# A change to a kernel

A Trainium2 kernel in Tile. Each change is traced through the code before it is run; then its result is given, and at the end why.

## The inputs

From the reference program:

~~~python
D_MODEL = 2048
BATCH = 1
SEQ = 512
DEPTH = 2
N_MIXERS = 2
N_RET_LAYERS = (DEPTH + 1) // 2
N_MLA_LAYERS = DEPTH // 2
EPS = 1e-6
ROPE_BASE = 10000.0
BLOCK = 128
RET_HEADS = 8
RET_DK = D_MODEL // RET_HEADS
RET_DV = 2 * RET_DK
RET_WIDTH = RET_HEADS * RET_DV
RET_QK = RET_HEADS * RET_DK
RET_IN = 2 * RET_QK + 2 * RET_WIDTH
MLA_HEADS = 16
MLA_NOPE = 128
MLA_ROPE = 64
MLA_V = 128
MLA_Q_RANK = 512
MLA_KV_RANK = 512
MLA_WIDTH = MLA_HEADS * MLA_V
MLA_IN = MLA_Q_RANK + MLA_KV_RANK + MLA_ROPE + MLA_WIDTH
kernel_name = "hybrid_retention_mla_adaln"
_drawn_inputs = setup_inputs
def setup_inputs(seed: int = 0) -> dict:
    key = jax.random.key(seed)
    ks = jax.random.split(key, 18)
    def w(k, shape, fan_in, gain=1.0):
        return jax.random.normal(k, shape, jnp.float32) * (gain * fan_in ** -0.5)
    def gain(k, shape):
        return 1.0 + 0.05 * jax.random.normal(k, shape, jnp.float32)
    x = jax.random.normal(ks[0], (BATCH, SEQ, D_MODEL), jnp.float32)
    c = jax.random.normal(ks[1], (BATCH, D_MODEL), jnp.float32)
    start = jax.random.randint(ks[2], (BATCH, 1), 0, 1024, dtype=jnp.int32)
    positions = start + jnp.arange(SEQ, dtype=jnp.int32)[None, :]
    return {
        "x": x,
        "c": c,
        "positions": positions,
        "ada_w": w(ks[3], (DEPTH, D_MODEL, 3 * D_MODEL), D_MODEL, 0.5),
        "ada_b": 0.01 * jax.random.normal(ks[4], (DEPTH, 3 * D_MODEL), jnp.float32),
        "norm_g": gain(ks[5], (DEPTH, D_MODEL)),
        "ret_w_in": w(ks[6], (N_RET_LAYERS, D_MODEL, RET_IN), D_MODEL),
        "ret_gn_g": gain(ks[7], (N_RET_LAYERS, RET_WIDTH)),
        "ret_w_out": w(ks[8], (N_RET_LAYERS, RET_WIDTH, D_MODEL), RET_WIDTH),
        "mla_w_in": w(ks[9], (N_MLA_LAYERS, D_MODEL, MLA_IN), D_MODEL),
        "mla_q_norm_g": gain(ks[10], (N_MLA_LAYERS, MLA_Q_RANK)),
        "mla_w_uq": w(ks[11], (N_MLA_LAYERS, MLA_Q_RANK, MLA_HEADS * (MLA_NOPE + MLA_ROPE)), MLA_Q_RANK),
        "mla_kv_norm_g": gain(ks[12], (N_MLA_LAYERS, MLA_KV_RANK)),
        "mla_w_ukv": w(ks[13], (N_MLA_LAYERS, MLA_KV_RANK, MLA_HEADS * (MLA_NOPE + MLA_V)), MLA_KV_RANK),
        "mla_w_out": w(ks[14], (N_MLA_LAYERS, MLA_WIDTH, D_MODEL), MLA_WIDTH),
        "final_norm_g": gain(ks[15], (D_MODEL,)),
    }
def setup_inputs(seed=0):
    import zlib
    import numpy as np
    out = dict(_drawn_inputs(seed))
    spreads = {}
    factors = {'ada_b': 5.757,
     'norm_g': 2.897,
     'ret_gn_g': 5.685,
     'mla_q_norm_g': 8.0,
     'mla_kv_norm_g': 8.0}
    for name, (base, spread) in spreads.items():
        noise = np.random.default_rng([zlib.crc32(name.encode()), seed]).standard_normal(out[name].shape)
        drawn = base * np.exp(spread * noise) if base else spread * noise
        out[name] = jnp.asarray(drawn.astype(out[name].dtype))
    for name, factor in factors.items():
        out[name] = (out[name] * factor).astype(out[name].dtype)
    return out
~~~

## The kernel

This version passes the check below. Parts that the changes do not touch are left out, as marked.

~~~python
import math
from contextlib import ExitStack, contextmanager
import concourse.bass as bass
import concourse.tile as tile
from concourse import mybir
from concourse.masks import make_causal_mask, make_identity
from concourse._compat import with_exitstack
F32 = mybir.dt.float32
F32R = mybir.dt.float32r
I32 = mybir.dt.int32
AF = mybir.ActivationFunctionType
ALU = mybir.AluOpType
AX = mybir.AxisListType
P = 128
T = 512
NT = T // P
D = 2048
KD = D // P
EPS = 1e-6
RH = 8
# ... lines 21 to 25 left out
def shape_constants():
# ... lines 27 to 34 left out
    dec = np.where(diff >= 0, gamma[:, None, None] ** np.maximum(diff, 0)[None], 0.0) * 0.0625
    return rot, dec.astype(np.float32)
@with_exitstack
def hybrid_trunk_kernel(
# ... lines 39 to 57 left out
    decay,
    out,
):
    nc = tc.nc
    PE, ACT, DVE, POOL = nc.tensor, nc.scalar, nc.vector, nc.gpsimd
# ... lines 63 to 65 left out
    base = ctx.enter_context(tc.tile_pool(name="base", bufs=1))
    psum = ctx.enter_context(tc.tile_pool(name="psum", bufs=4, space=bass.MemoryType.PSUM))
    dram = ctx.enter_context(tc.tile_pool(name="dram", bufs=1, space=bass.MemoryType.DRAM))
    qk_d = dram.tile([RH * T, T], F32, name="qk_d")
    v_d = dram.tile([RH * T, T], F32, name="v_d")
# ... lines 71 to 76 left out
    def big(name, dt=F32R):
        return base.tile([P, 2, T], dt, tag="big", bufs=16, name=name)
    def k4(name, dt=F32R):
        return base.tile([P, 2, T], dt, tag="k4", bufs=8, name=name)
# ... lines 81 to 84 left out
    def acc(name):
        return psum.tile([P, T], F32, tag="acc", bufs=4, name=name)
    def aux(name):
        return psum.tile([P, T], F32, tag="aux", bufs=4, name=name)
# ... lines 89 to 96 left out
    mhalf = base.tile([P, NT], F32, name="mhalf")
    DVE.memset(mhalf, -0.5)
    rt = base.tile([P, 4], F32, name="rt")
    def rsqrt(src, n, mul, name):
        v = small(f"{name}_v", n)
        DVE.tensor_scalar(out=v, in0=src, scalar1=mul, scalar2=EPS, op0=ALU.mult, op1=ALU.add)
        r = small(f"{name}_r", n)
        POOL.tensor_tensor(out=r, in0=v, in1=mhalf[:, :n], op=ALU.pow)
        return r
    def split(src, hi, lo):
        ACT.copy(hi, src)
        DVE.tensor_sub(lo, src, hi.bitcast(F32))
    def load_w(parts, a, b, name, later=None, where=None):
# ... lines 110 to 112 left out
        where = where or (("whi", 3), ("wlo", 3))
        hi, lo = (
            base.tile([P, a, b], F32R, tag=tag, bufs=n, name=f"{name}_{p}") for p, (tag, n) in zip(("hi", "lo"), where)
        )
        if later is None:
            split(raw, hi, lo)
        else:
            later.append(lambda: split(raw, hi, lo))
# ... lines 121 to 125 left out
    def mm3(o, lhs, rhs, first, last, seeded=False):
        PE.matmul(o, lhs[0], rhs[0], start=first and not seeded, stop=False, skip_group_check=seeded)
        PE.matmul(o, lhs[0], rhs[1], start=False, stop=False, skip_group_check=seeded)
        return PE.matmul(o, lhs[1], rhs[0], start=False, stop=last, skip_group_check=seeded)
    def chunk(units, banks, lhs, rhs, evac, tail=1, order=None, seeded=False):
        nu, nb = len(units), len(banks)
        order = order or range(nb)
        def emit(w, kts, ki, b, first, last):
            mm3(banks[b], lhs(w, ki, kts[ki], b), rhs(w, ki, kts[ki], b), first, last, seeded)
        for ui, (load, kts) in enumerate(units[: nu - tail]):
            w = load()
            steps = [(ki, b) for ki in range(len(kts)) for b in order]
            if ui == 0:
                steps = [(ki, b) for b in order for ki in range(len(kts))]
            for ki, b in steps:
                emit(w, kts, ki, b, ui == 0 and ki == 0, False)
            yield
        ws = [(load(), kts) for load, kts in units[nu - tail :]]
        for b in range(nb):
            for ti, (w, kts) in enumerate(ws):
# ... lines 146 to 149 left out
    def run(gen, n=None, each=None):
        i = 0
        while n is None or i < n:
            if each is not None:
                each(i)
            if next(gen, StopIteration) is StopIteration:
# ... lines 156 to 171 left out
    for r0, n, which, src in (
# ... lines 173 to 179 left out
    ):
        POOL.dma_start(vrows[r0 : r0 + n, which, :], src.rearrange("(r p) -> r p", p=P))
# ... lines 182 to 188 left out
    def modulate(i, ps_shift, ps_scale, k0, n):
        if ps_shift is not None:
            DVE.tensor_add(b_col[i][:, k0 : k0 + n], ps_shift, bias_c[i][:, k0 : k0 + n])
        if ps_scale is not None:
# ... lines 193 to 215 left out
    def rotary_tables(cos, sin, col, signed, name, queue):
# ... lines 217 to 229 left out
        rest, step = 2 * math.pi, 2.0**-9
        for _ in range(4):
            part = math.floor(rest / step) * step
            rest -= part
            step *= 2.0**-12
# ... lines 235 to 266 left out
    first_sets = {
        "qk": (4, lambda w, kt, b: (w_block(w, kt % 2, b), act_row(hT[kt]))),
# ... lines 269 to 274 left out
    def first_load(kind, u):
        cn = 384 if kind == "g" else 512
        tags = (("k4b", 4), ("k4b", 4)) if kind == "g" else (("whi", 3), ("wlo", 3))
        raw = base.tile([P, 2, cn], F32, tag="raw", bufs=3, name=f"{kind}0_{u}_raw")
        c0 = {"v": 4096, "g": 8192}.get(kind)
        for dst, src in qk_parts(0, u) if kind == "qk" else [(whole, rows(w_ret_in, u, 2, c0, cn))]:
            nc.sync.dma_start(dst(raw), src)
        def prepare():
            hl = [base.tile([P, 2, cn], F32R, tag=t, bufs=n, name=f"{kind}0_{u}_{t}{i}") for i, (t, n) in enumerate(tags)]
            split(raw, *hl)
            loaded[kind, u] = hl
        return prepare
# ... lines 287 to 298 left out
    def sum_columns(u, am, rest=()):
        ps = aux(f"mc_{u}")
        terms = [(aw[:, k % 2], cact[:, k : k + 1]) for k, aw in rest] + [(am, crow)]
        nt = len(terms)
        for i, (src, col) in enumerate(terms):
            for c_ in range(4):
                PE.matmul(
# ... lines 306 to 309 left out
    def swap(old, new):
        if old is not None:
            partial[old] = []
            for b, ps in enumerate(banks[old]):
                keep = l0p.tile([P, T], F32, tag="part", bufs=5, name=f"part_{old}_{len(loaded)}_{b}")
                ACT.copy(keep, ps)
                partial[old].append(keep)
        banks[new] = [acc(f"{new}0_{len(loaded)}_{b}") for b in range(4)]
        for b, keep in enumerate(partial.pop(new, ())):
            ACT.copy(banks[new][b], keep)
    def products(kind, kt):
        n, operands = first_sets[kind]
        for late in (False, True):
            for b in range(n):
# ... lines 324 to 327 left out
                for i, j in (low,) if late else passes:
                    PE.matmul(
                        o, lhs[i], rhs[j], start=kt == 0 and i + j == 0, stop=kt == KD - 1 and late, skip_group_check=True
                    )
    A_, V_, T_, S_ = (getattr(mybir.EngineType, e) for e in ("Activation", "DVE", "PE", "SP"))
    @contextmanager
    def behind(*engines):
        with ExitStack() as stack:
            for e in engines:
                ins = next((i for i in reversed(nc.cur_bb.bb.instructions) if i.engine == e), None)
                if ins is not None:
# ... lines 339 to 343 left out
    xs = [[big(f"x_{t}_{j}", F32) for j in range(2)] for t in range(NT)]
    for t in range(NT):
# ... lines 346 to 350 left out
    for i in range(NU):
        first_aw.append(queued(load_shift_scale, 0, i))
    prepares = {("qk", 0): queued(first_load, "qk", 0)}
    ss = [small(f"x_ss_{t}", 2) for t in range(NT)]
    norm = [None] * NT
# ... lines 356 to 381 left out
    xT = [k4(f"xT_{u}", F32) for u in range(NU)]
    def transpose(kt):
        ps = aux(f"xT_ps_{kt}")
        for t in range(NT):
            PE.transpose(
# ... lines 387 to 390 left out
        return lambda: ACT.copy(xT[kt // 2][:, kt % 2, :], ps)
# ... lines 392 to 394 left out
    vps = aux("vps")
    queued(PE.transpose, vps[:, 0:P], vrows[:, 0, :], ident)
    queued(PE.transpose, vps[:, P : 2 * P], vrows[:, 1, :], ident)
# ... lines 398 to 400 left out
    queued(prepares["qk", 0])
    mc = queued(sum_columns, 0, am, [(k, first_aw[k // 2]) for k in range(DIRECT, KD)])
    def make_first(u, mc):
# ... lines 404 to 411 left out
        for kt in (2 * u, 2 * u + 1):
            hT[kt] = big(f"hT_{kt}")
# ... lines 414 to 416 left out
    swap(None, "qk")
    banks["g"] = [aux(f"g0_{b}") for b in range(3)]
    for u in range(NU):
        here, there = ("qk", "v") if u % 2 == 0 else ("v", "qk")
# ... lines 421 to 459 left out
        else:
            for b, ps in enumerate(banks["v"]):
                st = tmp(f"v0_st{b}")
                queued(ACT.copy, st, ps)
                POOL.dma_start(v_d[b * P : (b + 1) * P, :], st)
            queued(swap, None, "qk")
            for _ in tables:
                pass
            for n, t in enumerate(ret_tables):
# ... lines 469 to 473 left out
    qk0, g0 = banks["qk"], banks["g"]
# ... lines 475 to 477 left out
    def keep_rows(ps, dst_d, r0, name, func=AF.Identity, own=None):
        st = lpp.tile([P, T], F32, tag="st", bufs=2, name=name) if own is None else own(name)
        ACT.activation(st, ps, func)
        POOL.dma_start(dst_d[r0 : r0 + P, :], st)
    H = T // 2
    sums = {}
    def sums_tile(n):
        shape = [P, 2, 2, H]
        if n < 8:
            return base.tile(shape, F32R, tag="k4", bufs=8, name=f"sums_{n}")
# ... lines 488 to 503 left out
    def form(n, u, b):
# ... lines 505 to 511 left out
    class Step:
        def __init__(self, load=None, prepare=None, multiply=None, follow=None, rows=0, sums=None, banks_free=False):
            self.units = [(load, prepare)] if load else []
            self.multiply, self.follow = multiply, follow or (lambda: None)
            self.rows, self.sums, self.banks_free = rows, sums, banks_free
            self.beside = {"load": [], "form": [], "multiply": []}
    def plain_steps(nu, kn, parts, cn, name, take, n, lhs, rhs, evac, **kw):
        banks = {}
        def step(u):
            w = {}
            def load():
                w["raw"] = base.tile([P, kn, cn], F32, tag="raw", bufs=3, name=f"{name}_{u}_r")
                for dst, src in parts(u):
                    nc.sync.dma_start(dst(w["raw"]), src)
            def prepare():
                w["hl"] = [
                    base.tile([P, kn, cn], F32R, tag=tag, bufs=3, name=f"{name}_{u}_{tag[1]}") for tag in ("whi", "wlo")
                ]
                split(w["raw"], *w["hl"])
            def multiply():
# ... lines 532 to 534 left out
                order = [(ki, b) for ki in range(kn) for b in range(n)]
                if u in (0, nu - 1):
                    order = [(ki, b) for b in range(n) for ki in range(kn)]
                for ki, b in order:
                    last = u == nu - 1 and ki == kn - 1
                    mm3(banks[b], lhs(w["hl"], ki, u * kn + ki, b), rhs(w["hl"], ki, u * kn + ki, b), u + ki == 0, last)
            def follow():
# ... lines 542 to 544 left out
            return Step(load, prepare, multiply, follow, **{k: v(u) for k, v in kw.items()})
        return [step(u) for u in range(nu)]
# ... lines 547 to 549 left out
    def raw_tile(shape, name):
        turn[0] += 1
        if turn[0] % 2:
            return base.tile(shape, F32, tag="raw", bufs=3, name=f"{name}_r")
        return lpp.tile(shape, F32, tag="own_r", bufs=3, name=f"{name}_r")
    def part_tiles(shape, name):
        turn[1] += 1
        pool, tags, n = (lpp, ("own_h", "own_l"), 1) if turn[1] % 4 == 0 else (base, ("whi", "wlo"), 3)
        return [pool.tile(shape, F32R, tag=tag, bufs=n, name=f"{name}_{tag[-2]}") for tag in tags]
    def seven_steps(h):
        x_, s_, y_, z_, m1, m4, m5 = ([None] * 2 for _ in range(7))
        def block(kt, j):
            return wvg[kt * P : (kt + 1) * P, j, h * T : (h + 1) * T]
        def product(banks, n, u, w, first):
            for b in range(2):
                a = form(n, u, b)
                PE.matmul(banks[b], a[0], w[0], start=first, stop=False, skip_group_check=True)
                PE.matmul(banks[b], a[0], w[1], start=False, stop=False, skip_group_check=True)
                PE.matmul(banks[b], a[1], w[0], start=False, stop=True, skip_group_check=True)
        def put_by(ps, name):
            m = tmp(name)
            ACT.copy(m, ps)
            return m
        def step(second, u):
            n = f"vg{h}_{int(second)}{u}"
            w = {}
            def load():
                e_shape = [P, T] if second else [P, 2, T]
                if second:
                    w["o"], w["e"] = raw_tile([P, 2, T], f"{n}o"), raw_tile(e_shape, f"{n}e")
                    nc.sync.dma_start(w["o"], block(2 * u + 1, slice(0, 2)))
                    nc.sync.dma_start(w["e"], block(2 * u, 1))
                else:
                    w["e"], w["o"] = raw_tile(e_shape, f"{n}e"), raw_tile([P, 2, T], f"{n}o")
                    nc.sync.dma_start(w["e"], block(2 * u, slice(0, 2)))
                    nc.sync.dma_start(w["o"], block(2 * u + 1, slice(0, 2)))
            def prepare():
                e, o = w["e"], w["o"]
                if not second:
                    eh, el = part_tiles([P, 2, T], f"{n}e")
                    DVE.tensor_sub(e[:, 1, :], e[:, 1, :], e[:, 0, :])
                    ACT.copy(eh, e)
# ... lines 592 to 595 left out
                    ACT.copy(oh, o)
# ... lines 597 to 599 left out
                else:
                    oh, ol = part_tiles([P, 2, T], f"{n}o")
                    ACT.copy(oh, o)
# ... lines 603 to 605 left out
                    ACT.copy(eh, e)
# ... lines 607 to 609 left out
            def multiply():
                if not second:
                    if u == 0:
                        for f, l, t in ((acc, x_, "x"), (acc, s_, "s"), (aux, z_, "z"), (aux, y_, "y")):
# ... lines 614 to 623 left out
            def follow():
# ... lines 625 to 633 left out
                if second and u == KD // 2 - 1:
                    for b in range(2):
                        keep_rows(x_[b], v_d, h * T + b * P, f"v{h}_st{b}")
                    for b in range(2):
                        keep_rows(s_[b], g_d, h * T + b * P, f"g{h}_st{b}", AF.Silu, tmp)
                    for b in range(2):
                        r0 = h * T + (2 + b) * P
                        DVE.tensor_add(m4[b], m4[b], y_[b])
                        POOL.dma_start(v_d[r0 : r0 + P, :], m4[b])
                        DVE.tensor_add(m5[b], m5[b], y_[b])
                        ACT.activation(m5[b], m5[b], AF.Silu)
                        POOL.dma_start(g_d[r0 : r0 + P, :], m5[b])
            return Step(load, prepare, multiply, follow, rows=int(second and (u % 2 == 1 or (h > 5 and u > 0))))
        return [step(second, u) for second in (False, True) for u in range(KD // 2)]
# ... lines 648 to 651 left out
    steps = plain_steps(
        2, 8, lambda u: [(whole, rows(w_ret_in, u, 8, 8192 + 384, P))], P, "g03", aux, 1,
# ... lines 654 to 656 left out
    for h in range(1, RH):
        if h < 6:
            steps += plain_steps(
                8, 2, qk_parts_of(h), 512, f"qk{h}", acc, 4,
                lambda w, ki, kt, b: w_block(w, ki, b), lambda w, ki, kt, b: act_row(hT[kt]),
                lambda b, ps, h=h: keep_rows(ps, qk_d, (4 * h + b) * P, f"qk{h}_st{b}", own=in_turn(b)),
# ... lines 663 to 666 left out
        steps += seven_steps(h)
    ripe, summed, clock = [], [], [0]
    def later_modulation(pool, pieces, tags=("bm", "bw")):
        for i, sect, part in pieces:
# ... lines 671 to 673 left out
            for k in range(KD):
# ... lines 675 to 678 left out
                def add(aw=aw, am=am, k=k, what=(name, i, sect, part, am)):
# ... lines 680 to 684 left out
                    if k == KD - 1:
                        ripe.append((clock[0], what))
                yield add
    def sum_modulation(age=2):
        while ripe and clock[0] - ripe[0][0] >= age:
            name, i, sect, part, am = ripe.pop(0)[1]
            if sect < 2:
                ps = aux(f"{name}_ps")
                for b in range(8):
                    PE.matmul(
                        ps[:, b : b + 1], am[:, b // 4, b % 4 * P : (b % 4 + 1) * P], crow, start=True, stop=True
                    )
                summed.append((name, i, sect, part, None, ps))
                continue
            for j in range(2):
                ps = aux(f"{name}_ps{j}")
                PE.matmul(ps, ones, am[:, j, :], start=True, stop=True)
# ... lines 702 to 704 left out
                summed.append((name, i, sect, n0, brow, ps))
    def use_modulation():
        while summed:
            name, i, sect, part, brow, ps = summed.pop(0)
            if sect < 2:
                mc = ps[:, 0:8]
                modulate(i, mc if sect == 0 else None, mc if sect == 1 else None, part * 8, 8)
                continue
            row = tmp(f"{name}_row{part}")
            DVE.tensor_add(row[0:1, :], ps[0:1, :], brow[0:1, :])
            POOL.dma_start(gate_d[i : i + 1, part : part + 512], row[0:1, :])
    pools = {}
    def l1_tile(tag, bufs, name, shape=(P, T), dt=F32):
        return pools["l1"].tile(list(shape), dt, tag=tag, bufs=bufs, name=name)
    def odd(name):
        n_odd[0] += 1
        return l1_tile("odd1" if n_odd[0] > 2 else "odd0", 2, name, (P, 2, T), F32R)
    n_odd = [0]
    rotary = []
    def rope_half(b1, b2, second, dst, name):
        cos, sin = rotary
        t1, t2 = (tmp(f"{name}_t{i}") for i in range(2))
        DVE.tensor_mul(t1, b1, sin if second else cos)
        DVE.tensor_mul(t2, b2, cos if second else sin)
        (DVE.tensor_add if second else DVE.tensor_sub)(t1, t1, t2)
# ... lines 730 to 747 stand in the diff
                nc.sync.dma_start(sg[j], g_d[h * T + j * P : h * T + (j + 1) * P, :])
        def rope(n, j):
            dst = (own2 or own)(f"qk_{h}_{n}_{j}p")
            rope_half(raws[f"qk{n}0"], raws[f"qk{n}1"], j == 1, dst, f"rope_{h}_{n}_{j}")
            qk.append(dst)
        def scores():
            aside["s"] = []
            for m in range(NT):
                n = T - m * P
                ps = aux(f"s_{h}_{m}")
                for j in range(2):
                    q, k = qk[j], qk[2 + j]
                    mm3(ps[:, :n], act_block(k, m), (q[:, 0, m * P :], q[:, 1, m * P :]), j == 0, j == 1)
                aside["s"].append(ps)
        def decay_scores():
            for m, ps in enumerate(aside["s"]):
                n = T - m * P
                st = tmp(f"s_{h}_{m}f")
                DVE.tensor_mul(st[:, :n], ps[:, :n], aside["dec"][:, :n])
                if m < 3:
                    dst = k4b(f"sT_{h}_{m}")
                    s_hl.append((dst[:, 0, :n], dst[:, 1, :n]))
                    if m == 1:
                        spare = dst
                else:
                    s_hl.append((spare[:, 0, 384:512], spare[:, 1, 384:512]))
                split(st[:, :n], *s_hl[m])
        def split_v():
            for t in range(NT):
                v.append(own(f"v_{h}_{t}"))
                split(raws[f"v{t}"], v[t][:, 0, :], v[t][:, 1, :])
        def values():
            for i in range(NT):
                ps = aux(f"y_{h}_{i}")
# ... lines 782 to 784 left out
                ys.append(ps)
        def group_norm():
            stats = small(f"bn_{h}", 2 * NT)
            for i in range(NT):
                st = l1_tile("st6", 4, f"st_{h}_{i}", (P, 6))
                DVE.bn_stats(out=st, in_=ys[i])
                DVE.bn_aggr(out=stats[:, 2 * i : 2 * i + 2], in_=st)
            var = small(f"var_{h}", NT)
            DVE.tensor_copy(var, stats.rearrange("p (i s) -> p i s", s=2)[:, :, 1])
            r = rsqrt(var, NT, 1.0, f"gn_{h}")
            nmr = small(f"nmr_{h}", NT)
# ... lines 796 to 799 left out
            for i in range(NT):
                y = l1_tile("yn", 4, f"yn_{h}_{i}")
                ACT.activation(y, ys[i], AF.Identity, bias=nmr[:, i : i + 1], scale=r[:, i : i + 1])
                yn.append(y)
        def gate():
            if h > 0:
                for y, g in zip(yn, sg):
                    DVE.tensor_mul(y, y, g)
        def transposes():
            aside["yT"] = []
            for j in range(4):
                ps = aux(f"yT_{h}_{j}")
                for i in range(NT):
                    PE.transpose(ps[:, i * P : (i + 1) * P], yn[i][:, j * P : (j + 1) * P], ident)
                aside["yT"].append(ps)
        def store():
            for j, ps in enumerate(aside["yT"]):
                y2 = l1_tile("y2", 2, f"y2_{h}_{j}")
                gn = gn_c[:, h * 4 + j : h * 4 + j + 1]
                if h > 0:
                    ACT.activation(y2, ps, AF.Identity, scale=gn)
                else:
                    DVE.scalar_tensor_tensor(out=y2, in0=ps, scalar=gn, in1=sg[j], op0=ALU.mult, op1=ALU.mult)
                r0 = (h * 4 + j) * P
# ... lines 824 to 835 stand in the diff
        ]
    def place(pieces, block, first):
        for i, piece in enumerate(pieces):
            for kind, fn in piece.items():
                block[first + i].beside[kind].append(fn)
    def light(block, which):
        for i in which:
            block[i].rows = 1
        for i in range(4):
            block[i].banks_free = True
    block = []
    for h in (6, 7):
        block += plain_steps(
            8, 2, qk_parts_of(h), 512, f"qk{h}", acc, 4,
            lambda w, ki, kt, b: w_block(w, ki, b), lambda w, ki, kt, b: act_row(hT[kt]),
            lambda b, ps, h=h: keep_rows(
                ps, qk_d, (4 * h + b) * P, f"qk{h}_st{b}",
                own=tmp if h == 6 else lambda name: l1_tile("yn", 4, name),
            ),
# ... lines 855 to 863 stand in the diff
    def x1_block(t, r):
        if not x1:
            x1.extend([k4(f"x1_{t_}_{j}", F32) for j in range(2)] for t_ in range(NT))
# ... lines 867 to 873 stand in the diff
        ACT.copy(x1_block(t, r), o1_banks[n, r, t])
    o1_res, o1_gates, o1_in = {}, {}, {}
    def load_residual(r, t, tag):
        o1_res[t, r] = l1_tile(tag, 4, f"o1_xr{r}_{t}")
        nc.sync.dma_start(o1_res[t, r], x[t * P : (t + 1) * P, r * T : (r + 1) * T])
    def load_gate(r):
        o1_gates[r] = l1_tile("sg", 5, f"o1_gate{r}")
        nc.sync.dma_start(o1_gates[r], gate_d[0][r * T : (r + 1) * T].partition_broadcast(P))
    def x1_out(r, t):
        g, v = tmp(f"o1_g{r}_{t}"), x1_block(t, r)
        DVE.tensor_mul(g, o1_banks[3, r, t], o1_gates[r])
        DVE.tensor_add(v, g, o1_res[t, r])
        junk = tmp(f"x1_sq{t}_{r}")
        ACT.activation(junk, v, AF.Square, accum_out=ss1[t][:, r : r + 1])
        POOL.dma_start(x1_d[t * P : (t + 1) * P, r * T : (r + 1) * T], v)
    def o1_input(n, u):
        raw = []
        r0 = (4 * n + u) * 2 * P
        def load():
            raw.append(l1_tile("in", 1, f"o1_in{n}_{u}", (P, 2, T)))
            nc.sync.dma_start(raw[0], y2_d[r0 : r0 + 2 * P, :].rearrange("(k p) n -> p k n", p=P))
        def prepare():
            o1_in[n, u] = big(f"o1_h{n}_{u}"), big(f"o1_l{n}_{u}")
            split(raw[0], *o1_in[n, u])
        return load, prepare
    def o1_unit(n, r, u, kn, cn, where=(("whi", 3), ("wlo", 3))):
        w = []
        def load():
            w.append(base.tile([P, kn, cn], F32, tag="raw", bufs=3, name=f"o1_{n}_{r}_{u}_r"))
            nc.sync.dma_start(w[0], rows(w_ret_out[2 * n * T : 2 * (n + 1) * T], u, kn, r * T, cn))
        def prepare():
            hl = [base.tile([P, kn, cn], F32R, tag=t, bufs=b, name=f"o1_{n}_{r}_{u}_{t}{i}") for i, (t, b) in enumerate(where)]
            split(w[0], *hl)
            w[:] = hl
        return w, (load, prepare)
    def o1_product(n, w, kt, ki, t, r, cols=slice(0, T), last=False):
        hi, lo = o1_in[n, kt // 2]
        a = tuple(p[:, kt % 2, t * P : (t + 1) * P] for p in (hi, lo))
        o = o1_banks[n, r, t]
        first = n == 0 and kt == 0
        for i, j in ((0, 0), (0, 1), (1, 0)):
            PE.matmul(
                o, a[i], w[j][:, ki, cols], start=first and i + j == 0, stop=last and i == 1, skip_group_check=True
            )
    def round_steps(n, r, done):
        res = []
        for u in range(NU1):
            w, unit = o1_unit(n, r, u, 2, T)
            step = Step()
            step.units = [unit]
            def multiply(u=u, w=w):
                order = [(ki, t) for ki in range(2) for t in range(NT)]
                if u in (0, NU1 - 1):
                    order = [(ki, t) for t in range(NT) for ki in range(2)]
                for ki, t in order:
                    if (n, r, t) not in o1_banks:
                        seed(n, r, t)
                    o1_product(n, w, 2 * u + ki, ki, t, r, last=u == NU1 - 1 and ki == 1)
            def follow(u=u):
                if u == NU1 - 1:
                    for t in range(NT):
                        done(t)
# ... lines 936 to 1001 stand in the diff
            ps = aux(f"x1T_{tp}_{kt}")
            for ki in range(2):
                for t in (2 * tp, 2 * tp + 1):
                    k_ = kt + ki
                    o = ki * 256 + (t % 2) * P
                    PE.transpose(
                        ps[:, o : o + P],
                        x1[t][k_ // 8][:, (k_ % 8) // 4, (k_ % 4) * P : (k_ % 4 + 1) * P],
                        ident,
                    )
            for ki in range(2):
                k_ = kt + ki
                if h2[k_] is None:
                    h2[k_] = big(f"h2_{k_}")
                sc, bi = a_col[1][:, k_ : k_ + 1], b_col[1][:, k_ : k_ + 1]
                src = ps[:, ki * 256 : (ki + 1) * 256]
                hi, lo = (h2[k_][:, a, tp * 256 : (tp + 1) * 256] for a in range(2))
                hf = tmp(f"h2f_{tp}_{k_}")[:, :256]
                ACT.activation(hi, src, AF.Identity, bias=bi, scale=sc)
                if ki == 0:
                    ACT.activation(hf, src, AF.Identity, bias=bi, scale=sc)
                else:
                    DVE.tensor_scalar(out=hf, in0=src, scalar1=sc, scalar2=bi, op0=ALU.mult, op1=ALU.add)
                DVE.tensor_sub(lo, hf, hi.bitcast(F32))
    def x1_token(t):
        s1 = small(f"x1_s1_{t}")
        DVE.tensor_reduce(out=s1, in_=ss1[t], axis=AX.X, op=ALU.add)
        r = rsqrt(s1, 1, 1.0 / D, f"x1_{t}")
        ACT.activation(x1[t][0], x1[t][0], AF.Identity, scale=r)
        DVE.tensor_scalar(out=x1[t][1], in0=x1[t][1], scalar1=r, scalar2=None, op0=ALU.mult)
        if t == 3:
            h2_pair(0, 8, KD)
            h2_pair(1, 0, KD)
    def all_rows():
        yield from later_modulation(lpp, [(i, s_, n) for i, s_ in ((0, 2), (1, 0)) for n in range(2)])
        while "l1" not in pools:
# ... lines 1038 to 1051 stand in the diff
    n_loaded = 3
    n_prepared = prepare_for(0)
    for b in range(4):
        queued(keep_rows, qk0[b], qk_d, b * P, f"qk0_st{b}", AF.Identity, in_turn(b))
    for b in range(3):
        queued(keep_rows, g0[b], g_d, b * P, f"g0_st{b}", AF.Silu, tmp)
    for i, step in enumerate(steps):
        clock[0] = i
        if i == n_p:
            lp.__exit__(None, None, None)
            l1 = tc.tile_pool(name="l1", bufs=1)
            pools["l1"] = l1.__enter__()
            with behind(S_):
                for n, name in enumerate(("cos", "sin")):
                    rotary.append(rot(pools["l1"], name))
                    nc.sync.dma_start(rotary[n], tables_d[n * P : (n + 1) * P, :])
        with behind(S_):
            while n_loaded < min(n_prepared + 3, len(loads)):
                loads[n_loaded]()
                n_loaded += 1
            for load in step.beside["load"]:
                load()
        n_prepared += prepare_for(i + 1)
        with behind(V_, A_):
            use_modulation()
            for form_ in step.beside["form"]:
                form_()
        with behind(T_):
            if step.banks_free:
                sum_modulation()
        with behind(T_):
            step.multiply()
        with behind(T_):
            for multiply in step.beside["multiply"]:
                multiply()
        with behind(V_, A_):
# ... lines 1088 to 1090 left out
            if step.sums is not None:
                form_sums(step.sums)
        if i + 1 < len(steps):
            for _ in range(steps[i + 1].rows):
                with behind(S_):
                    fetched += [f for f in (next(later, None),) if f is not None]
        with behind(V_, A_, T_):
            step.follow()
    assert next(later, None) is None and not fetched and not ripe and not summed
    l1.__exit__(None, None, None)
    def out_projection(
        tile_, src_d, w, gate, res, name, keep, stage_out, first_hooks, after_token, once=False, seeded=False, final=True
    ):
        nk = src_d.shape[0] // P
# ... lines 1105 to 1109 left out
        def evac(t, r, ps):
            dst = keep[t][r // 2][:, r % 2, :]
            if not final:
                ACT.copy(dst, ps)
# ... lines 1114 to 1124 left out
        def parts(r, u):
            r = 0 if once else r
            if u not in ins:
                ins[u] = (
                    base.tile([P, 2, T], F32, tag="raw", bufs=3, name=f"{name}_in{u}") if once
                    else big(f"{name}_in{u}", F32)
                )
                nc.sync.dma_start(ins[u], src_d[u * 2 * P : (u + 1) * 2 * P, :].rearrange("(k p) n -> p k n", p=P))
            if (r, u) not in split_ins:
                own = big if once else k4b
# ... lines 1135 to 1141 left out
        def bank(f, r, t):
            ps = f(f"{name}_{r}_{t}")
            if seeded:
                if f is aux:
                    some = parts(0, 0)[0]
                    PE.matmul(ps, some[:, 0, 0:P], some[:, 0, :], start=True, stop=True)
                ACT.copy(ps, keep[t][r // 2][:, r % 2, :])
            return ps
        for r in range(2 if final else 4):
            run(
                chunk(
                    [(lambda u=u: unit(r, u, 2, T), [2 * u, 2 * u + 1]) for u in range(nk // 2)],
                    [bank((acc, aux)[r % 2 if final else 0], r, t) for t in range(NT)],
# ... lines 1155 to 1161 left out
        half = [[bank(f, 2 + j, t) for t in range(NT)] for j, f in enumerate((acc, aux))]
# ... lines 1163 to 1166 left out
        run(
            chunk(
                [
                    (lambda u=u: unit(2, u, 1, 2 * T, 2 * (("big", 16),) if nk - 4 <= u < nk - 2 else None), [u])
                    for u in range(nk)
                ],
                [half[b % 2][b // 2] for b in range(2 * NT)],
                lambda w_, ki, kt, b: lhs(w_, ki, kt, b // 2),
                lambda w_, ki, kt, b: tuple(a[:, 0, (b % 2) * T : (b % 2 + 1) * T] for a in w_[0]),
                evac2, tail=4, order=[0, 2, 4, 6, 1, 3, 5, 7], seeded=seeded,
            )
        )
    def next_row():
        clock[0] += 1
        with behind(V_, S_):
# ... lines 1182 to 1184 left out
            fetched[:] = [f for f in (next(later, None),) if f is not None]
# ... lines 1186 to 1189 left out
    def low_rank(c0, g_c, name):
        cn = [None] * NT
# ... lines 1192 to 1198 left out
        run(
            chunk(
                head_units(w_mla_in, 8, c0, 512, name), [acc(f"{name}_{t}") for t in range(NT)],
# ... lines 1202 to 1204 left out
        def finish_():
            res = []
            for j in range(4):
                ps = aux(f"{name}T_{j}")
                for t in range(NT):
                    PE.transpose(ps[:, t * P : (t + 1) * P], cn[t][:, j * P : (j + 1) * P], ident)
                dst = k4(f"{name}T_{j}")
# ... lines 1212 to 1215 left out
                res.append(dst)
# ... lines 1217 to 1220 left out
    for _ in rotary_tables(cos2, sin2, 1, True, "mla", nc.sync):
        pass
    fin_kv = low_rank(512, kvn_c, "ckv")
    def rope_quads(ps, name):
        sw, t1 = tmp(f"{name}_sw"), tmp(f"{name}_t1")
        for qd in range(4):
            ACT.copy(sw[32 * qd : 32 * qd + 32, :], ps[32 * (qd ^ 1) : 32 * (qd ^ 1) + 32, :])
# ... lines 1228 to 1233 left out
    def rope_queries(ps, dst, name):
        t1 = rope_quads(ps, name)
        for s in range(2):
            own, other = (slice(64 * (s ^ j), 64 * (s ^ j) + 64) for j in range(2))
            ACT.copy(dst[own, s, :], t1[own, :])
            DVE.tensor_sub(dst[other, s, :], t1[own, :], dst[own, s, :].bitcast(F32))
    kr = big("kr")
    def kr_unit(u):
        raw = base.tile([P, 8, 64], F32, tag="raw", bufs=3, name=f"kr_raw{u}")
        nc.sync.dma_start(raw, rows(w_mla_in, u, 8, 1024, 64))
        hi = base.tile([P, 8, 2, 64], F32R, tag="whi", bufs=3, name=f"kr_hi{u}")
        lo = base.tile([P, 8, 2, 64], F32R, tag="wlo", bufs=3, name=f"kr_lo{u}")
# ... lines 1246 to 1248 left out
    run(
        chunk(
            [(lambda u=u: kr_unit(u), list(range(8 * u, 8 * u + 8))) for u in range(2)],
            [acc("kr_ps")],
# ... lines 1253 to 1266 left out
    assert next(later, None) is None and not fetched and not ripe and not summed
    later = later_modulation(l2p, [(1, 2, n) for n in range(2)])
    for gi in range(4):
        def g2_evac(b, ps, gi=gi):
            sgs = l2p.tile([P, T], F32, tag="sg", bufs=3, name=f"sgs_{gi}_{b}")
            ACT.activation(sgs, ps, AF.Silu)
            r0 = (gi * 4 + b) * P
            POOL.dma_start(sg2_d[r0 : r0 + P, :], sgs)
        run(
            chunk(
                head_units(w_mla_in, 8, 1088 + gi * 512, 512, f"g2_{gi}"), [acc(f"g2_{gi}_{b}") for b in range(4)],
# ... lines 1278 to 1288 left out
    def attention(h, qn, qr, kn, v, s):
        pn = []
        for i in range(NT):
            n = (i + 1) * P
            ps = aux(f"a_{h}_{i}")
            mm3(ps[:, :n], act_block(qn, i), (kn[:, 0, :n], kn[:, 1, :n]), True, False)
            for a in range(2):
                PE.matmul(ps[:, :n], qr[:, s, i * P : n], kr[:, a, :n], start=False, stop=a == 1)
# ... lines 1297 to 1307 left out
            pn.append(p_)
        yield
        ptb = [aux(f"pT_{h}_{j}") for j in range(3)]
        place = [(0, 0), (1, 0), (2, 0), (1, 384)]
        pt = [l2p.tile([P, 2, T], F32R, tag="pt", bufs=4, name=f"pt_{h}_{j}") for j in range(3)]
        for j, ms in ((0, (0,)), (1, (1, 3)), (2, (2,))):
            for m in ms:
                for i in range(m, NT):
                    o = place[m][1] + (i - m) * P
                    PE.transpose(ptb[j][:, o : o + P], pn[i][:, m * P : (m + 1) * P], ident)
# ... lines 1318 to 1320 left out
        po = aux(f"o_{h}")
        for m in range(NT):
            j, o = place[m]
            w = T - m * P
            mm3(
# ... lines 1326 to 1328 left out
                m == 0, m == NT - 1,
# ... lines 1330 to 1336 left out
    def pair_tiles(pr):
        qn = [big(f"qn_{pr}_{s}") for s in range(2)]
        qr = big(f"qr_{pr}")
        kn = [big(f"kn_{pr}_{s}") for s in range(2)]
        v = [base.tile([P, 2, 2, 256], F32R, tag="big", bufs=16, name=f"v2_{pr}_{j}") for j in range(2)]
        return qn, qr, kn, v
    def uq_chunk(pr, qn, qr):
        def unit(u):
            raw = base.tile([P, 2, 384], F32, tag="raw", bufs=3, name=f"uq_raw{pr}_{u}")
            nc.sync.dma_start(raw, rows(w_uq, u, 2, pr * 384, 384))
            hi = base.tile([P, 2, 384], F32R, tag="whi", bufs=3, name=f"uq_hi{pr}_{u}")
            lo = base.tile([P, 2, 384], F32R, tag="wlo", bufs=3, name=f"uq_lo{pr}_{u}")
# ... lines 1349 to 1360 left out
        return chunk(
            [(lambda u=u: unit(u), [2 * u, 2 * u + 1]) for u in range(2)], [acc(f"uq_{pr}_{b}") for b in range(3)],
            lambda w, ki, kt, b: w_block(w, ki, b), lambda w, ki, kt, b: act_row(cqT[kt]), evac,
        )
    def ukv_chunk(pr, kn, v):
        kb = [acc(f"uk_{pr}_{b}") for b in range(2)]
        vb = [acc(f"uv_{pr}_{b}") for b in range(2)]
        outs = kb + [vb[t // 2][:, (t % 2) * 256 : (t % 2 + 1) * 256] for t in range(NT)]
# ... lines 1369 to 1404 left out
    x2 = [[k4(f"x2_{t}_{j}", F32) for j in range(2)] for t in range(NT)]
    ss2 = [small(f"x2_ss{t}", 4) for t in range(NT)]
# ... lines 1407 to 1410 left out
        tag, bufs = {"res": ("pp", 5), "gate": ("sg", 3), "final": ("o2", 2)}[kind]
# ... lines 1412 to 1436 left out
def kernel(**inputs):
# ... lines 1438 to 1443 left out
    rot, dec = shape_constants()
    named = [(f"in_{n}_dram", _np.ascontiguousarray(inputs[n])) for n in _INS]
    named += [("const_rot_dram", rot), ("const_decay_dram", dec)]
    arrays, args = {}, []
    for name, a in named:
        arrays[name] = a
        args.append(nc.dram_tensor(name, a.shape, _mybir.dt.from_np(a.dtype), kind="ExternalInput").ap())
    args.append(nc.dram_tensor("out_0_dram", (1, T, D), _mybir.dt.float32, kind="ExternalOutput").ap())
# ... lines 1452 to 1455 left out
~~~

## The check

Each version is built for the chip and then run in the instruction-level simulator with its race detector on. The run must end, and the outputs must be finite and agree with the reference within bounds. A version can fail by a data race, a semaphore race, a deadlock, NaN or inf, wrong values, a read of memory that it has not written, or a refusal by the build. The simulator fills memory that was never written with NaN and refuses most reads of bytes that still belong to an earlier tile. Tile gives a tile its slot at its first write; tiles of one tag take their slots in the order in which the code first writes them, while other ready work may be reordered; a deadlock over slots is found when the kernel is built. The race detector takes semaphore waits and drains, with what follows from them, as order. Queue order serves between TensorE's matmuls and transposes, except in the row-tile case below; on another engine it does not order a compute instruction's write after an earlier compute instruction's read, whatever the distance. It also counts as data races, when nothing orders them, two engines on one PSUM bank and 32-partition quadrant, reads included; two matmuls from different row tiles of one tiling mode into one bank and quadrant; and two Pool instructions in which different Q7 cores both read or both write the same 16 partitions, the cores being counted from each operand's start partition. A wait on an engine's compute instruction covers its earlier compute instructions. Most reads of SBUF or PSUM bytes last written under another tensor's name are refused, padding included.

## Change 1, to the kernel above

~~~diff
--- before.py
+++ after.py
@@ -730,18 +730,18 @@
         split(t1, dst[:, 0, :], dst[:, 1, :])
     def retention(h, own, own2=None):
         raws, sg, qk, v, s_hl, aside, ys, yn = {}, [], [], [], [], {}, [], []
-        def fetch(key, src_d, r0):
-            raws[key] = l1_tile("ld", 4, f"{key}_{h}_r")
+        def fetch(key, tag, src_d, r0):
+            raws[key] = l1_tile(tag, 4, f"{key}_{h}_r")
             nc.sync.dma_start(raws[key], src_d[r0 : r0 + P, :])
         def load_qk(n):
-            if n == 0:
-                aside["dec"] = l1_tile("dec", 1, f"dec_{h}")
-                nc.sync.dma_start(aside["dec"], decay[h])
             for j in range(2):
-                fetch(f"qk{n}{j}", qk_d, (4 * h + 2 * n + j) * P)
-        def load_v(t0):
-            for t in (t0, t0 + 1):
-                fetch(f"v{t}", v_d, h * T + t * P)
+                fetch(f"qk{n}{j}", "ld", qk_d, (4 * h + 2 * n + j) * P)
+        def load_decay():
+            aside["dec"] = l1_tile("dec", 1, f"dec_{h}")
+            nc.sync.dma_start(aside["dec"], decay[h])
+        def load_v():
+            for t in range(NT):
+                fetch(f"v{t}", "yn", v_d, h * T + t * P)
         def load_gates():
             for j in range(4):
                 sg.append(l1_tile("sg", 5, f"sg_{h}_{j}"))
@@ -824,12 +824,15 @@
                 POOL.dma_start(y2_d[r0 : r0 + P, :], y2)
         return [
             {"load": lambda: load_qk(0)},
-            {"load": lambda: load_qk(1), "form": lambda: rope(0, 0)},
-            {"form": lambda: rope(0, 1)},
-            {"load": lambda: load_v(0), "form": lambda: rope(1, 0)},
-            {"load": load_gates, "form": lambda: rope(1, 1), "multiply": scores},
-            {"load": lambda: load_v(2), "form": decay_scores},
-            {"form": split_v, "multiply": values},
+            {"form": lambda: rope(0, 0)},
+            {"load": lambda: load_qk(1), "form": lambda: rope(0, 1)},
+            {},
+            {"form": lambda: rope(1, 0)},
+            {"load": load_decay, "form": lambda: rope(1, 1)},
+            {},
+            {"multiply": scores},
+            {"load": load_v, "form": decay_scores},
+            {"load": load_gates, "form": split_v, "multiply": values},
             {"form": group_norm},
             {"form": gate, "multiply": transposes},
             {"form": store},
@@ -855,9 +858,8 @@
         )
     n_p = len(steps)
     light(block, ())
-    place(retention(0, k4), block, 0)
-    place(retention(1, k4, odd), block, 6)
     steps += block
+    heads = [retention(0, k4), retention(1, k4, odd)]
     x1 = []
     ss1 = [small(f"x1_ss{t}", 4) for t in range(NT)]
     NU1 = 4
@@ -867,7 +869,7 @@
         return x1[t][r // 2][:, r % 2, :]
     o1_banks = {}
     def seed(n, r, t):
-        o1_banks[n, r, t] = (aux if n == 3 and r % 2 else acc)(f"o1_{n}_{r}_{t}")
+        o1_banks[n, r, t] = (aux if n == 3 and r in (1, 2) else acc)(f"o1_{n}_{r}_{t}")
         if n > 0:
             ACT.copy(o1_banks[n, r, t], x1_block(t, r))
     def keep_sums(n, r, t):
@@ -936,66 +938,72 @@
             step.multiply, step.follow = multiply, follow
             res.append(step)
         return res
-    def kept_then(n, r, after):
+    def go_on(n, r, after):
         def done(t):
+            if after is None:
+                o1_banks[n + 1, r, t] = o1_banks[n, r, t]
+                return
             keep_sums(n, r, t)
-            if after[0] > 0:
-                seed(*after, t)
+            seed(n, after, t)
         return done
     for n in range(3):
         block = []
-        for r in range(4):
-            block += round_steps(n, r, kept_then(n, r, (n, r + 1) if r < 3 else (n + 1, 0)))
-        for i in range(2):
-            place(retention(2 * n + 2 + i, big), block, 6 * i)
-        light(block, (0, 1, 2, 3, 4, 6, 9, 10, 12, 14, 15))
+        cols = range(4) if n % 2 == 0 else range(3, -1, -1)
+        for r, after in zip(cols, [*cols[1:], None]):
+            block += round_steps(n, r, go_on(n, r, after))
+        heads += [retention(2 * n + 2 + i, big) for i in range(2)]
+        light(block, (0, 1, 2, 3, 4, 6, 7, 11, 12, 13, 15))
         steps += block
-    last_r = []
-    block = round_steps(3, 0, lambda t: x1_out(0, t)) + round_steps(3, 1, lambda t: (x1_out(1, t), seed(3, 3, t)))
-    wide = [o1_unit(3, 2, u, 1, 2 * T, 2 * (("big", 16),) if u in (4, 5) else (("whi", 3), ("wlo", 3))) for u in range(8)]
-    order = [(r, t) for r in (2, 3) for t in range(NT)]
+    block = round_steps(3, 3, lambda t: x1_out(3, t)) + round_steps(3, 2, lambda t: (x1_out(2, t), seed(3, 1, t)))
+    wide = [o1_unit(3, 0, u, 1, 2 * T, 2 * (("big", 16),) if u in (4, 5) else (("whi", 3), ("wlo", 3))) for u in range(8)]
+    order = [(r, t) for r in range(2) for t in range(NT)]
     for u in range(4):
         step = Step()
         step.units = [[wide[0]], [wide[1]], [wide[2], wide[4]], [wide[3], wide[5]]][u]
         step.units = [unit for _, unit in step.units]
         step.multiply = lambda u=u: [
-            o1_product(3, wide[u][0], u, 0, t, r, slice((r - 2) * T, (r - 1) * T)) for r, t in order
+            o1_product(3, wide[u][0], u, 0, t, r, slice(r * T, (r + 1) * T)) for r, t in order
         ]
         block.append(step)
     for t in range(NT):
         step = Step()
         step.units = [wide[u][1] for u in (6, 7)] if t == 0 else []
-        step.multiply = lambda t=t: [one_token(t, r) for r in (2, 3)]
-        step.follow = lambda t=t: (x1_out(2, t), x1_out(3, t), x1_token(t))
+        step.multiply = lambda t=t: [one_token(t, r) for r in range(2)]
+        step.follow = lambda t=t: (x1_out(0, t), x1_out(1, t), x1_token(t))
         block.append(step)
     def one_token(t, r):
-        if (t, r) == (3, 3):
+        if (t, r) == (3, 1):
             queued(h2_pair, 0, 0, 8)
         for u in range(4, 8):
-            o1_product(3, wide[u][0], u, 0, t, r, slice((r - 2) * T, (r - 1) * T), u == 7)
+            o1_product(3, wide[u][0], u, 0, t, r, slice(r * T, (r + 1) * T), u == 7)
     def write_whole(t):
         some = o1_in[3, 0][0]
-        o1_banks[3, 1, t] = aux(f"o1_3_1_{t}")
-        PE.matmul(o1_banks[3, 1, t], some[:, 0, 0:P], some[:, 0, :], start=True, stop=True)
+        o1_banks[3, 2, t] = aux(f"o1_3_2_{t}")
+        PE.matmul(o1_banks[3, 2, t], some[:, 0, 0:P], some[:, 0, :], start=True, stop=True)
     for t in range(NT):
         block[2].beside["multiply"].append(lambda t=t: write_whole(t))
-        block[3].beside["form"].append(lambda t=t: ACT.copy(o1_banks[3, 1, t], x1_block(t, 1)))
-        block[5].beside["form"].append(lambda t=t: seed(3, 2, t))
-        block[0].beside["load"].append(lambda t=t: load_residual(0, t, "yn"))
-        block[2].beside["load"].append(lambda t=t: load_residual(1, t, "ld"))
-        block[5].beside["load"].append(lambda t=t: load_residual(2, t, "yn"))
-        block[9].beside["load"].append(lambda t=t: load_residual(3, t, "ld"))
-    for r, i in enumerate((0, 2, 5, 6)):
+        block[3].beside["form"].append(lambda t=t: ACT.copy(o1_banks[3, 2, t], x1_block(t, 2)))
+        block[5].beside["form"].append(lambda t=t: seed(3, 0, t))
+        block[0].beside["load"].append(lambda t=t: load_residual(3, t, "yn"))
+        block[2].beside["load"].append(lambda t=t: load_residual(2, t, "ld"))
+        block[5].beside["load"].append(lambda t=t: load_residual(0, t, "yn"))
+        block[9].beside["load"].append(lambda t=t: load_residual(1, t, "ld"))
+    for r, i in ((3, 0), (2, 2), (0, 5), (1, 6)):
         block[i].beside["load"].append(lambda r=r: load_gate(r))
     block[1].banks_free = True
-    n_o1 = n_p + 16
     steps += block
+    for h, pieces in enumerate(heads):
+        place(pieces, steps, n_p + 16 * (h // 2) + 4 * (h % 2))
     for n in range(4):
         for u in range(4):
             load, prepare = o1_input(n, u)
-            i = n_o1 + 16 * n + u
-            steps[i - 2].beside["load"].append(load)
-            steps[i].units[0] = (steps[i].units[0][0], lambda a=steps[i].units[0][1], b=prepare: (a(), b()))
+            i = n_p + 16 * (n + 1) + u
+            if u < 2:
+                steps[i - 2].beside["load"].append(load)
+                steps[i].units.append((None, prepare))
+            else:
+                steps[i - 1].beside["load"].append(load)
+                steps[i - 1].beside["form"].append(prepare)
     h2 = [None] * KD
     def h2_pair(tp, k0, k1):
         for kt in range(k0, k1, 2):
@@ -1038,14 +1046,14 @@
             yield None
         yield from later_modulation(pools["l1"], [(1, 1, n) for n in range(2)], ("odd1", "odd0"))
     later = all_rows()
-    loads = [load for step in steps for load, _ in step.units]
+    loads = [load for step in steps for load, _ in step.units if load is not None]
     fetched = []
     def prepare_for(i):
         units = steps[i].units if i < len(steps) else ()
         with behind(V_, A_):
             for _, prepare in units:
                 prepare()
-        return len(units)
+        return sum(load is not None for load, _ in units)
     with behind(S_):
         for load in loads[:3]:
             load()
~~~

### Trace

1. Hunks in order.
   - `fetch` takes a tag. `load_v` fetches four tiles into `yn`, and `load_decay` is split off (`dec`, 1 slot).
   - The piece list grows to 13 entries (0 to 12).
   - Heads are collected in `heads` and placed later at `n_p + 16*(h//2) + 4*(h%2)`.
   - `seed` picks `aux` for n == 3, r in (1, 2).
   - `go_on` carries banks over between rounds, with snake column order. The `light` indices change.
   - The final block runs columns 3, 2, then 0 and 1 wide. Residual, gate and `write_whole` indices follow.
   - `o1_input` placement changes; units may hold `(None, prepare)`. `loads` and the `prepare_for` count skip None.

2. `ld`, 4 slots. Head 0 loads at steps 0 and 2 (from `n_p`). `rope(0, 1)` at 2 ends the first pair and `rope(1, 1)` at 5 ends the second. Head 1 loads at 4 and 6, after those reads, and finishes at 9. Head 2 starts at 16. In step 2 the new pair takes the other two slots. Closed.

3. `yn`, 4 slots. Head 0: v loaded at 8, split at 9, `group_norm` writes four at 10, `transposes` reads at 11. Head 1: load at 12, split 13, norm 14, transposes 15. `keep_rows` of qk7 takes four in the follow of step 15, emitted after those transposes. Head 2 loads at 24. Every new first write comes after the old tile's last read in code order. Shapes are all [P, T] F32, so the pool does not grow.

4. `dec`: head 0 loads at 5 and `decay_scores` reads at 8; head 1 loads at 9 and reads at 12; head 2 loads at 21. `sg`, 5 slots: head 0 loads at 9, and its `store` reads `sg[j]` at 12; head 1 loads at 13. Both close.

5. `aux`, 4 banks. Head 0: scores 7, decay 8, values 9, norm 10, transposes 11, store 12. Head 1: scores 11, decay 12, and so on. In step 11, head 0's `transposes` takes four banks, then head 1's `scores` asks for four before `store` is emitted. Can that be a cycle? Store reads only `yT`, `gn_c`, `sg` and a `y2` slot, and it comes before head 1's `decay_scores` in step 12's forms, since heads are placed in order. The preceding `prepare_for(13)` needs `whi`/`wlo` slots released by multiply 10. Follow 11 needs at most products of `step.multiply()`, emitted before the beside multiplies. `behind` ties an instruction only to its own engine. Nothing ahead of store on ACT or DVE waits for scores: TensorE stalls, then goes on.

6. `aux` at block borders. Head 1's transposes are at 15 and its store is a form of step 16; `sum_modulation` of 16 is emitted after that form. A sum at step 3 of a block is drained by `use_modulation` in step 4, before scores at 7. In the final block head 7's store is step 0, the possible sum is step 1 and its use step 2, then `write_whole` takes four banks. Closed.

7. `k4` and `odd`. Head 0 writes four qk tiles in `k4` (1, 2, 4, 5) and four v tiles at 9: 8 of 8. Head 1's qk goes to `odd0`/`odd1` and dies at scores 11; its v takes `k4` at 13, where head 0's qk is long dead. x1's first write is at follow 19. Rows using `odd` are fetched from step 15 on, since block 0 has no rows. Closed.

8. `big`, 16 slots, middle round n = 0. `o1_in` holds 8 through step 31. Head 2's qk: 17, 18, 20, 21, dead at 23. Head 3's qk: 21, 22, 24, 25. Head 2's v: 25. Peak at 25: 8 + 4 + 4 = 16. At 22: 8 + 4 + 2 = 14. Head 3's v at 29 is 8 + 4. At 31: 8 + 2 for the next round. The count fits exactly, with no wait on a later reader.

9. `o1_input`. With S the block start, u = 0 loads at S-2 and is prepared in step S-1; u = 1 loads at S-1, prepared in S. `in` has one slot, and the load of u = 1 precedes the split of u = 0 in code. That split needs its own earlier DMA and the preceding weight split, whose load was emitted earlier, so SP waits without a cycle. u = 2 loads and splits in S+1 and is multiplied in S+2; u = 3 does so in S+2 and S+3.

10. Are the y2 rows written by then? u = 0, 1 cover head 2n, stored at S-4, loaded at S-2 and S-1. u = 2, 3 cover head 2n+1, stored at S, loaded at S+1 and S+2. For n = 3, head 7 stores at `block[0]` and is loaded at `block[1]`. Write precedes read throughout.

11. Snake order. n = 0 runs 0, 1, 2, 3 and keeps 0 to 2; column 3 passes its banks to `o1_banks[1, 3, t]`. n = 1 runs 3, 2, 1, 0: it keeps 3, seeds 2 from x1, and carries 0. n = 2 starts with column 0, seeds 1, 2, and 3 (kept in n = 1), and carries 3. The final block starts with 3. Is any x1 part read unwritten? Column 3's first read is the n = 2 seed, after n = 1's keep. None.

12. Written-bits. `start` is set only for n = 0, kt = 0, i + j = 0, so carried banks add. Seeded banks follow full 512-column matmuls on the same acc slots. The Trainium skill's PSUM page says ScalarE writes leave the bits, and a matmul without first_mm adds where they are set. Column 2 gets full `start=True` products in all four aux banks; `seed(3, 1, t)` reuses those banks. `seed(3, 0, t)` at block 5 uses acc banks freed by `x1_out(3, t)` in step 3.

13. Final block indices. `wide` has r = 0 and cn = 2T: columns 0 to 1023, slices r*T. Residuals: 3 in `yn` at 0, read at 3; 2 in `ld` at 2, read at 7; 0 in `yn` at 5; 1 in `ld` at 9, both read from step 12 on. Gates 3, 2, 0, 1 at 0, 2, 5, 6: four in five slots. Gate column 3 is now wanted first; `(0, 2)` pieces for both halves lead `all_rows`, before `l1`.

14. Row count: 11 lit steps before and after, 33 in three blocks, for 32 adds. The 32nd falls on index 13 of the third block, so by final step 1 its age is above 2. The end assertion holds. `(None, prepare)` is skipped in both `loads` and the count, so raw lookahead stays three.

15. The riskiest new access is head 1's `scores` claiming aux banks held by head 0's `yT`. It is closed by store standing before `decay_scores` in step 12 and depending on nothing after those scores. The other tight place, 16 big tiles at step 25, fits. No fault follows from the printed lines; the forecast is a pass.

Verdict before the run: it passes the check (chance of passing: 84 in 100).

### Result

The version passed the check.

## Why change 1 passed

A near version deadlocked:

~~~text
DeadlockException: Deadlock detected!
Tile v2_0_r_7909 (needed by I-7910, InstDMACopy from kernel.py::735) is waiting for a slot of tag 'ld' of pool 'l1' (bufs=4); all of that tag's slots are held by qk10_1_r_7858, qk11_1_r_7860, v0_0_r_7809, v1_0_r_7811.
If the tiles on a line above must be live at the same time, raise bufs= for their tag or give some of them another tag.
  line 1460, in kernel: with _tile.TileContext(nc) as tc:
~~~

From that version to this one:

~~~diff
--- before.py
+++ after.py
@@ -731,16 +731,16 @@
     def retention(h, own, own2=None):
         raws, sg, qk, v, s_hl, aside, ys, yn = {}, [], [], [], [], {}, [], []
-        def fetch(key, src_d, r0):
-            raws[key] = l1_tile("ld", 4, f"{key}_{h}_r")
+        def fetch(key, tag, src_d, r0):
+            raws[key] = l1_tile(tag, 4, f"{key}_{h}_r")
             nc.sync.dma_start(raws[key], src_d[r0 : r0 + P, :])
         def load_qk(n):
-            if n == 0:
-                aside["dec"] = l1_tile("dec", 1, f"dec_{h}")
-                nc.sync.dma_start(aside["dec"], decay[h])
             for j in range(2):
-                fetch(f"qk{n}{j}", qk_d, (4 * h + 2 * n + j) * P)
-        def load_v(t0):
-            for t in (t0, t0 + 1):
-                fetch(f"v{t}", v_d, h * T + t * P)
+                fetch(f"qk{n}{j}", "ld", qk_d, (4 * h + 2 * n + j) * P)
+        def load_decay():
+            aside["dec"] = l1_tile("dec", 1, f"dec_{h}")
+            nc.sync.dma_start(aside["dec"], decay[h])
+        def load_v():
+            for t in range(NT):
+                fetch(f"v{t}", "yn", v_d, h * T + t * P)
         def load_gates():
             for j in range(4):
@@ -825,12 +825,12 @@
         return [
             {"load": lambda: load_qk(0)},
-            {"load": lambda: load_qk(1), "form": lambda: rope(0, 0)},
-            {"form": lambda: rope(0, 1)},
+            {"form": lambda: rope(0, 0)},
+            {"load": lambda: load_qk(1), "form": lambda: rope(0, 1)},
             {},
-            {"load": lambda: load_v(0), "form": lambda: rope(1, 0)},
-            {"form": lambda: rope(1, 1)},
-            {"load": lambda: load_v(2)},
+            {"form": lambda: rope(1, 0)},
+            {"load": load_decay, "form": lambda: rope(1, 1)},
+            {},
             {"multiply": scores},
-            {"form": decay_scores},
+            {"load": load_v, "form": decay_scores},
             {"load": load_gates, "form": split_v, "multiply": values},
             {"form": group_norm},
~~~

The tightest place is `ld`, 4 slots, with heads now overlapping 4 steps apart. Steps count from `n_p`.

In the near version `load_v(0)` at step 4 put `v0_0`, `v1_0` into `ld`, held until `split_v` at 9. Head 1 took the other two slots; its `load_qk(1)`, at 5, came before head 0's `load_v(2)`, at 6. The message shows this: `v2_0_r` waits while `qk10_1_r`, `qk11_1_r`, `v0_0_r`, `v1_0_r` hold all four. Head 1's pair is freed by its ropes at 8 and 9, which finish at 9.

The return path is likely this. At step 9 `prepare_for(10)` is written before both `split_v` and that last rope. With one unit a step and `n_prepared + 3`, step 10's weight load is emitted at step 7, behind the waiting `v2_0` load on the SP queue.

Now `fetch(f"v{t}", "yn", ...)` keeps v out of `ld`, and `load_qk(1)` sits at 2. Head 1's pairs load at 4 and 6, into slots whose readers stand at 1 and 2, and at 4 and 5. In `yn`, v loads at 8 and is split at 9, before `group_norm` at 10; head 1's v comes at 12, after head 0's `transposes` at 11.

The deciding rule is from the message: a tile waits until a slot of its tag is released.

The trace in hindsight. The forecast was right. Steps 2 and 3 decided it, by following `ld` and `yn`. Step 2 is false in "Head 1 loads at 4 and 6, after those reads": the load at 4 precedes head 0's `rope(1, 1)` at 5. It is safe because it takes the first pair's slots, last read at 2. Step 15 ranked the `aux` banks at 11 as riskiest; the near run shows the `ld` slots were the place that broke. The 32 adds of step 14 follow from two pieces of `for k in range(KD)`; where they land rests on left-out lines. The pass settles the doubts over `aux` at 11 and 16 `big` tiles at 25 for build and simulator; the chip was not run.

To carry over. When pipelined heads are moved to overlap, list for each tag the tiles of both heads in code order with each one's last reader, and check that no waiting load stands on the SP queue ahead of a load which that reader's engine needs first.
